# A change to a kernel

A Trainium2 kernel in Tile. Each change is traced through the code before it is run; then its result is given, and at the end why.

## The inputs

From the reference program:

~~~python
D_MODEL = 1024
BATCH = 1
SEQ = 1024
DEPTH = 2
HEAD_DIM = 64
N_MEM = 256
MEM_HEADS = 4
CROSS_WIDTH = MEM_HEADS * HEAD_DIM
MIX_WIDTH = 12 * HEAD_DIM
ATTN_WIDTH = MIX_WIDTH + CROSS_WIDTH
EPS = 1e-6
NEG = -1e30
MLA_HEADS = 12
MLA_Q_RANK = 384
MLA_KV_RANK = 256
MLA_NOPE = 64
MLA_ROPE = 32
MLA_V = 64
MLA_QK = MLA_NOPE + MLA_ROPE
ROPE_THETA = 10000.0
Q_BLOCK = 128
MLA_IN = MLA_Q_RANK + MLA_KV_RANK + MLA_ROPE + CROSS_WIDTH
SWA_Q_HEADS = 12
SWA_KV_HEADS = 4
SWA_GROUP = SWA_Q_HEADS // SWA_KV_HEADS
WINDOW = 128
SWA_IN = (SWA_Q_HEADS + 2 * SWA_KV_HEADS) * HEAD_DIM + CROSS_WIDTH
D_FF = 4 * D_MODEL
N_MLA_LAYERS = (DEPTH + 1) // 2
N_SWA_LAYERS = DEPTH // 2
kernel_name = "hybrid_mla_swa_sink_memx_sqrelu"
_drawn_inputs = setup_inputs
def setup_inputs(seed: int = 0) -> dict:
    key = jax.random.key(seed)
    ks = jax.random.split(key, 20)
    def w(k, shape, fan_in):
        return jax.random.normal(k, shape, jnp.float32) * (fan_in ** -0.5)
    def gain(k, shape):
        return 1.0 + 0.02 * jax.random.normal(k, shape, jnp.float32)
    x = jax.random.normal(ks[0], (BATCH, SEQ, D_MODEL), jnp.float32)
    mem = jax.random.normal(ks[1], (BATCH, N_MEM, D_MODEL), jnp.float32)
    offsets = jax.random.randint(ks[2], (BATCH, 1), 0, 1024, dtype=jnp.int32)
    positions = (offsets + jnp.arange(SEQ, dtype=jnp.int32)[None, :]).astype(jnp.int32)
    return {
        "x": x,
        "mem": mem,
        "positions": positions,
        "attn_norm_g": gain(ks[3], (DEPTH, D_MODEL)),
        "mlp_norm_g": gain(ks[4], (DEPTH, D_MODEL)),
        "mem_norm_g": gain(ks[5], (D_MODEL,)),
        "final_norm_g": gain(ks[6], (D_MODEL,)),
        "mla_w_in": w(ks[7], (N_MLA_LAYERS, D_MODEL, MLA_IN), D_MODEL),
        "mla_q_norm_g": gain(ks[8], (N_MLA_LAYERS, MLA_Q_RANK)),
        "mla_kv_norm_g": gain(ks[9], (N_MLA_LAYERS, MLA_KV_RANK)),
        "mla_w_uq": w(ks[10], (N_MLA_LAYERS, MLA_Q_RANK, MLA_HEADS * MLA_QK), MLA_Q_RANK),
        "mla_w_ukv": w(ks[11], (N_MLA_LAYERS, MLA_KV_RANK, MLA_HEADS * (MLA_NOPE + MLA_V)), MLA_KV_RANK),
        "swa_w_in": w(ks[12], (N_SWA_LAYERS, D_MODEL, SWA_IN), D_MODEL),
        "swa_sinks": 0.5 * jax.random.normal(ks[13], (N_SWA_LAYERS, SWA_Q_HEADS), jnp.float32),
        "w_mem_kv": w(ks[14], (DEPTH, D_MODEL, 2 * CROSS_WIDTH), D_MODEL),
        "w_o": w(ks[15], (DEPTH, ATTN_WIDTH, D_MODEL), ATTN_WIDTH),
        "mlp_w_up": w(ks[16], (DEPTH, D_MODEL, D_FF), D_MODEL),
        "mlp_w_down": w(ks[17], (DEPTH, D_FF, D_MODEL), D_FF),
    }
def setup_inputs(seed=0):
    import zlib
    import numpy as np
    out = dict(_drawn_inputs(seed))
    spreads = {}
    factors = {'attn_norm_g': 8.0,
     'mem_norm_g': 8.0,
     'final_norm_g': 20.532,
     'mla_q_norm_g': 8.0,
     'mla_kv_norm_g': 8.0,
     'swa_sinks': 161.588}
    for name, (base, spread) in spreads.items():
        noise = np.random.default_rng([zlib.crc32(name.encode()), seed]).standard_normal(out[name].shape)
        drawn = base * np.exp(spread * noise) if base else spread * noise
        out[name] = __import__('jax').numpy.asarray(drawn.astype(out[name].dtype))
    for name, factor in factors.items():
        out[name] = (out[name] * factor).astype(out[name].dtype)
    return out
~~~

## The kernel

This version passes the check below. Parts that the changes do not touch are left out, as marked.

~~~python
from contextlib import ExitStack
import numpy as np
import concourse.bass as bass
import concourse.tile as tile
from concourse import mybir
from concourse._compat import with_exitstack
F32 = mybir.dt.float32
F32R = mybir.dt.float32r
BF16 = mybir.dt.bfloat16
I32 = mybir.dt.int32
AF = mybir.ActivationFunctionType
ALU = mybir.AluOpType
AX = mybir.AxisListType.X
PSUM = bass.MemoryType.PSUM
DRAM = bass.MemoryType.DRAM
P = 128
D = 1024
S = 1024
NT = S // P
KT = D // P
FF = 4096
H = 12
EPS = 1e-6
NEG = -1e30
FAR = 1e33
QR, KVR, ROPE = 384, 256, 32
MLA_IN = 928
SWA_IN = 1536
MAGIC = 12582912.0
TWO_PI = 2.0 * np.pi
INV = [float(v) for v in (np.float32(10000.0) ** (-(np.arange(16, dtype=np.float32) * np.float32(2.0)) / np.float32(32.0))).astype(np.float32)]
SLOPES = [float(v) for v in (np.float32(2.0) ** (np.float32(-8.0) * (np.arange(12, dtype=np.float32) + np.float32(1.0)) / np.float32(12.0))).astype(np.float32)]
def parts(v, bits, n):
    out = []
    for _ in range(n):
        if v == 0.0:
            out.append(0.0)
            continue
        e = np.floor(np.log2(abs(v)))
        g = 2.0 ** (e - bits + 1)
        p = float(np.round(v / g) * g)
        out.append(p)
        v -= p
    return out
# ... lines 45 to 52 left out
):
# ... lines 54 to 57 left out
    def pool(name, side="left", space=None, bufs=1):
        kw = {"reuse_waits": "tile"}
        if space is not None:
            kw["space"] = space
        return tc.alloc_tile_pool(name=name, bufs=bufs, side=side, **kw)
    const = pool("const")
    ps_pool = pool("psum", space=PSUM)
    dram = ctx.enter_context(tc.tile_pool(name="dram", bufs=1, space=DRAM))
    def ps2(name):
        return ps_pool.tile([P, 1024], F32, tag="s", bufs=2, name=name)
    def ps1(name):
        return ps_pool.tile([P, 512], F32, tag="m", bufs=4, name=name)
    def f32(ap):
        return ap.bitcast(F32)
    def split(src, hi, lo, scale=None, lo_eng=None):
        if scale is None:
            nc.scalar.activation(hi, src, AF.Copy)
            (lo_eng or nc.vector).tensor_tensor(lo, src, f32(hi), ALU.subtract)
        else:
            nc.scalar.activation(hi, src, AF.Copy, scale=scale)
            nc.vector.scalar_tensor_tensor(lo, src, scale, f32(hi), ALU.mult, ALU.subtract)
    def mm3(ps, terms, first=True, last=True):
        n = len(terms)
        for i, (ah, al, bh, bl) in enumerate(terms):
            nc.tensor.matmul(ps, ah, bh, start=first and i == 0, stop=False)
            nc.tensor.matmul(ps, ah, bl, start=False, stop=False)
            nc.tensor.matmul(ps, al, bh, start=False, stop=last and i == n - 1)
    def mm3w(pss, terms):
        n = len(terms)
        for i, (ah, al, bs) in enumerate(terms):
            for ps, (bh, bl) in zip(pss, bs):
                nc.tensor.matmul(ps, ah, bh, start=i == 0, stop=False)
                nc.tensor.matmul(ps, ah, bl, start=False, stop=False)
            for ps, (bh, bl) in zip(pss, bs):
                nc.tensor.matmul(ps, al, bh, start=False, stop=i == n - 1)
    ident = const.tile([P, P], F32, name="ident")
    nc.gpsimd.memset(ident, 1.0)
    nc.gpsimd.affine_select(out=ident, in_=ident, compare_op=ALU.is_equal, fill=0.0, base=0, pattern=[[-1, P]], channel_multiplier=1)
    dmask = const.tile([P, P], F32, name="dmask")
    nc.gpsimd.memset(dmask, 0.0)
    nc.gpsimd.affine_select(out=dmask, in_=dmask, compare_op=ALU.is_ge, fill=NEG, base=0, pattern=[[-1, P]], channel_multiplier=1)
    eps_t = const.tile([P, 1], F32, name="eps_t")
    nc.gpsimd.memset(eps_t, EPS)
    sinks_b = const.tile([P, H], F32, name="sinks_b")
    nc.gpsimd.dma_start(out=sinks_b, in_=swa_sinks.partition_broadcast(P).rearrange("p o h -> p (o h)"))
    pos_i = const.tile([P, NT], I32, name="pos_i")
    with nc.allow_non_contiguous_dma(reason="positions, one per partition"):
        nc.gpsimd.dma_start(out=pos_i, in_=positions.rearrange("o (t p) -> p (o t)", p=P))
    def gain_b(pl, src, n, name):
        t = pl.tile([P, n], F32, name=name)
        nc.gpsimd.dma_start(out=t, in_=src.partition_broadcast(P))
        return t
    def gain_p(src, n, name):
        t = const.tile([P, n // P], F32, name=name)
        with nc.allow_non_contiguous_dma(reason="gains, one per partition"):
            nc.gpsimd.dma_start(out=t, in_=src.rearrange("(k p) -> p k", p=P))
        return t
# ... lines 115 to 120 left out
    def rstd_of(pl, src_parts, junk):
        k = len(src_parts)
        small_ct[0] += 1
        ss = pl.tile([P, 2], F32, tag="ss", bufs=4, name=f"ss{small_ct[0]}")
        rs = pl.tile([P, 2], F32, tag="rs", bufs=4, name=f"rs{small_ct[0]}")
        z = pl.tile([P, 2], F32, tag="zs", bufs=4, name=f"zs{small_ct[0]}")
# ... lines 127 to 137 left out
    def norm_y(pl, xt, name, bufs=2):
        y = pl.tile([P, D], F32, tag="y", bufs=bufs, name=f"y_{name}")
        rs = rstd_of(pl, [(xt, D)], y)
        nc.vector.tensor_scalar(y, xt, rs[:, 0:1], None, ALU.mult)
        return y
    def T_split(y, hi, lo, name):
        for a in range(0, KT, 4):
            ps = ps1(f"psT_{name}_{a}")
            for i in range(4):
                nc.tensor.transpose(ps[:, i * P : (i + 1) * P], y[:, (a + i) * P : (a + i + 1) * P], ident)
            split(ps.rearrange("p (k c) -> p k c", k=4), hi[:, a : a + 4], lo[:, a : a + 4])
    cosb = const.tile([P, NT, 16], F32, name="cosb")
    sinb = const.tile([P, NT, 16], F32, name="sinb")
    def rope_tables():
        tp = pool("ropet")
        V = nc.vector
        n = [0]
        def tmp():
            n[0] += 1
            return tp.tile([P, NT * 16], F32, name=f"rt{n[0]}")
        def rnd(src, mul):
            r = tmp()
            V.tensor_scalar(r, src, mul, MAGIC, ALU.mult, ALU.add)
            V.tensor_scalar(r, r, -MAGIC, None, ALU.add)
            return r
        def less(acc, k, c):
            V.scalar_tensor_tensor(acc, k, -c, acc, ALU.mult, ALU.add)
        def reduced(src):
            r = tmp()
            V.tensor_copy(r, src)
            k = rnd(src, 1.0 / TWO_PI)
            for c in parts(TWO_PI, 11, 4):
                less(r, k, c)
            return r
        def reduced_prod(h, c):
            k = rnd(h, c / TWO_PI)
            acc = tmp()
            V.memset(acc, 0.0)
            for pc, qc in zip(parts(c, 12, 4), parts(TWO_PI, 12, 4)):
                V.scalar_tensor_tensor(acc, h, pc, acc, ALU.mult, ALU.add)
                less(acc, k, qc)
            return acc
        posf = tp.tile([P, NT], F32, name="posf")
# ... lines 181 to 200 left out
        nc.scalar.activation(hs, th, AF.Sin, scale=0.5)
# ... lines 202 to 205 left out
    def rope(pl, src, dst, t, nh):
# ... lines 207 to 209 left out
        a = pl.tile([P, nh, 16], F32, tag="ra", bufs=2, name=f"ra{rope_ct[0]}")
        b = pl.tile([P, nh, 16], F32, tag="rb", bufs=2, name=f"rb{rope_ct[0]}")
        x1, x2 = src[:, :, 0:16], src[:, :, 16:32]
        V = nc.vector
# ... lines 214 to 221 left out
    def mem_kv(layer, kv, memT_h, memT_l, pl, wtag_bufs=3):
        wh = [pl.tile([P, KT, 256], F32R, name=f"wmh{layer}_{i}", tag=f"wmh{i}") for i in range(2)]
        wl = [pl.tile([P, KT, 256], F32R, name=f"wml{layer}_{i}", tag=f"wml{i}") for i in range(2)]
        for kt in range(KT):
            for i in range(2):
                raw = pl.tile([P, 256], F32, tag="wraw", bufs=wtag_bufs, name=f"wmr{layer}_{kt}_{i}")
# ... lines 228 to 236 left out
        for t in range(2):
# ... lines 238 to 240 left out
            split(pv, kv.v[:, t, :, 0:64], kv.v[:, t, :, 64:128])
    def dup_split(ps, kh, kl):
        nc.scalar.activation(kh[0:64], ps, AF.Copy)
        nc.scalar.activation(kh[64:128], ps, AF.Copy)
        nc.vector.tensor_tensor(kl[0:64], ps, f32(kh[0:64]), ALU.subtract)
        nc.vector.tensor_tensor(kl[64:128], ps, f32(kh[64:128]), ALU.subtract)
    def stack_split(ps, qs, scale):
        nc.scalar.activation(qs[0:64], ps, AF.Copy, scale=scale)
        nc.vector.scalar_tensor_tensor(qs[64:128], ps, scale, f32(qs[0:64]), ALU.mult, ALU.subtract)
    def add_halves(pl, ps, dst, n, name):
        tmp = pl.tile([64, 512], F32, tag="oh", bufs=2, name=f"oh_{name}")
        nc.scalar.activation(tmp[:, :n], ps[64:128, :n], AF.Copy)
        return tmp
    def pv_mm(po, terms):
        last = len(terms) - 1
        if not last:
            v_, ph, pl_, _ = terms[0]
            nc.tensor.matmul(po[0:64], v_[:, 0:64], ph, start=True, stop=False)
            nc.tensor.matmul(po[0:64], v_[:, 64:128], ph, start=False, stop=False)
            nc.tensor.matmul(po[0:64], v_[:, 0:64], pl_, start=False, stop=True)
            return
        for i, (v_, ph, pl_, c0) in enumerate(terms):
            if i:
                nc.tensor.matmul(po[0:64, c0:], v_[:, 0:64], pl_[:, c0:], start=False, stop=False)
            nc.tensor.matmul(po[:, c0:], v_, ph[:, c0:], start=i == 0, stop=i == last)
            if i == 0:
                nc.tensor.matmul(po[0:64], v_[:, 0:64], pl_, start=False, stop=False)
    def cross(layer, kv, qc, oc, pl):
        pv_, pT = {}, {}
        def c_qk(n):
            nm = f"{layer}_{n}"
            ps = ps2(f"pscx{nm}")
            for h in range(4):
                o = ps[:, h * 256 : (h + 1) * 256]
                q = qc[:, h, n * P : (n + 1) * P]
                nc.tensor.matmul(o, q, kv.kh[:, h, :], start=True, stop=False)
                nc.tensor.matmul(o, q, kv.kl[:, h, :], start=False, stop=True)
            pv_[n] = softmax4(pl, ps, nm)
        def c_T(n):
            g, b = n // 2, n % 2
            if b == 0:
                pT[g] = [pl.tile([P, 4, 2, 256], F32R, tag=f"cp{e}", bufs=1, name=f"cp{e}{layer}_{g}") for e in "hl"]
            p = pv_.pop(n)
            for j in range(2):
                pt = ps1(f"pscT{layer}_{n}_{j}")
                for i in range(4):
                    nc.tensor.transpose(pt[:, i * P : (i + 1) * P], p[:, j * 512 + i * P : j * 512 + (i + 1) * P], ident)
                for e in range(2):
                    o = [t[:, 2 * j + e, :, b * P : (b + 1) * P] for t in pT[g]]
                    split(pt[:, e * 256 : (e + 1) * 256].rearrange("p (k c) -> p k c", k=2), o[0], o[1])
        def c_pv(g):
            th, tl = pT.pop(g)
            for h in range(4):
                po = ps1(f"psco{layer}_{g}_{h}")[:, :256]
                pv_mm(po, [(kv.v[:, k, h, :], th[:, h, k, :], tl[:, h, k, :], 0) for k in range(2)])
                tmp = add_halves(pl, po, None, 256, f"c{layer}_{g}_{h}")
                r = slice((h % 2) * 64, (h % 2) * 64 + 64)
                nc.vector.tensor_tensor(oc[r, h // 2, g * 256 : (g + 1) * 256], po[0:64, :], tmp[:, :256], ALU.add)
# ... lines 299 to 305 left out
    def softmax4(pl, ps, nm):
        p = pl.tile([P, 1024], F32, tag="cp", bufs=2, name=f"cp{nm}")
        st = pl.tile([P, 12], F32, tag="cst", bufs=4, name=f"cst{nm}")
        nmx, sm, rc = st[:, 0:4], st[:, 4:8], st[:, 8:12]
        nc.vector.reduce_max(nmx, ps.rearrange("p (h k) -> p h k", h=4), axis=AX, negate=True)
        for h in range(4):
            nc.scalar.activation(p[:, h * 256 : (h + 1) * 256], ps[:, h * 256 : (h + 1) * 256], AF.Exp, bias=nmx[:, h : h + 1], accum_out=sm[:, h : h + 1])
        nc.vector.reciprocal(rc, sm)
        for h in range(4):
            nc.vector.tensor_scalar(p[:, h * 256 : (h + 1) * 256], p[:, h * 256 : (h + 1) * 256], rc[:, h : h + 1], None, ALU.mult)
        return p
    def mem_T(pl):
        mh = pl.tile([P, KT, 256], F32R, name="memTh")
        ml = pl.tile([P, KT, 256], F32R, name="memTl")
        for t in range(2):
            xt = pl.tile([P, D], F32, tag="xt", bufs=2, name=f"mem{t}")
            nc.sync.dma_start(out=xt, in_=mem[t * P : (t + 1) * P, :])
            y = norm_y(pl, xt, f"mem{t}")
            T_split(y, mh[:, :, t * P : (t + 1) * P], ml[:, :, t * P : (t + 1) * P], f"mem{t}")
        return mh, ml
    def kv_tiles(pl, layer):
        kv = MemKV()
        kv.kh = pl.tile([P, 4, 256], F32R, name=f"kmh{layer}")
        kv.kl = pl.tile([P, 4, 256], F32R, name=f"kml{layer}")
        kv.v = pl.tile([P, 2, 4, 128], F32R, name=f"vm{layer}")
        return kv
    ocp = pool("ocp")
    oc = ocp.tile([P, 2, S], F32, name="oc")
    xq = pool("xq")
    qc = xq.tile([P, 4, S], F32R, name="qc0")
    kv0 = kv_tiles(xq, 0)
    cp = pool("cp", "right")
    cTh = cp.tile([P, 5, S], F32R, name="cTh")
    cTl = cp.tile([P, 5, S], F32R, name="cTl")
    krT = cp.tile([32, S], F32, name="krT")
    pa = pool("pa")
    xts = []
    def load_x(t):
        xt = pa.tile([P, D], F32, tag="xt", bufs=2, name=f"x0_{t}")
        nc.sync.dma_start(out=xt, in_=x[t * P : (t + 1) * P, :])
        return xt
    xts = [load_x(0), load_x(1)]
    wih = pa.tile([P, KT, MLA_IN], F32R, name="wih")
    wil = pa.tile([P, KT, MLA_IN], F32R, name="wil")
    for kt in range(KT):
        raw = pa.tile([P, MLA_IN], F32, tag="wraw", bufs=2, name=f"wir{kt}")
# ... lines 352 to 354 left out
    CQC, CKR = 640, 896
    xT, cs_ = {}, {}
    def a_T(t):
        y = norm_y(pa, xts[t], f"a{t}")
        xh = pa.tile([P, KT, P], F32R, tag="xh", bufs=2, name=f"xh{t}")
        xl = pa.tile([P, KT, P], F32R, tag="xl", bufs=2, name=f"xl{t}")
        T_split(y, xh, xl, f"a{t}")
        if t + 2 < NT:
            xts.append(load_x(t + 2))
        xT[t] = (xh, xl)
    def a_in(t):
        xh, xl = xT.pop(t)
        ps = ps2(f"psin{t}")
        mm3w([ps[:, 0:512], ps[:, 512:MLA_IN]],
             [(xh[:, kt, :], xl[:, kt, :], [(wih[:, kt, 0:512], wil[:, kt, 0:512]), (wih[:, kt, 512:MLA_IN], wil[:, kt, 512:MLA_IN])]) for kt in range(KT)])
        c = pa.tile([P, MLA_IN], F32, tag="c", bufs=2, name=f"c{t}")
        rs = rstd_of(pa, [(ps[:, 0:QR], QR), (ps[:, QR : QR + KVR], KVR)], c)
        nc.vector.tensor_scalar(c[:, 0:QR], ps[:, 0:QR], rs[:, 0:1], None, ALU.mult)
        nc.vector.tensor_scalar(c[:, QR : QR + KVR], ps[:, QR : QR + KVR], rs[:, 1:2], None, ALU.mult)
        nc.scalar.activation(c[:, CQC : CQC + 256], ps[:, 672:928], AF.Copy, scale=0.125)
        rope(pa, ps[:, 640:672].rearrange("p (h c) -> p h c", h=1), c[:, CKR : CKR + 32].rearrange("p (h c) -> p h c", h=1), t, 1)
        cs_[t] = c
# ... lines 377 to 379 left out
        pt = [ps1(f"psct{t}_{i}") for i in range(2)]
# ... lines 381 to 383 left out
        pv = [q.rearrange("p (k c) -> p k c", k=4) for q in pt]
# ... lines 385 to 403 left out
    kv_d = [dram.tile([P, 1024], F32, name=f"kvd{i}") for i in range(3)]
# ... lines 405 to 409 left out
    qn = qnp.tile([P, 6, S], F32, name="qn")
    kvp = pool("kvp")
    kn = kvp.tile([P, 6, S], F32, name="kn")
    v = kvp.tile([P, NT, H * 64], F32, name="v")
    qr = kvp.tile([P, 3, S], F32, name="qr")
    krs = kvp.tile([32, S], F32, name="krs")
    nc.vector.tensor_copy(krs, krT)
    wu = pool("wu", "right")
    def wpair(k, n, name):
        return [wu.tile([P, k, n], F32R, name=f"{name}{e}") for e in "hl"]
    wqn, wqr, wkn, wkv = wpair(3, 768, "wqn"), wpair(3, 384, "wqr"), wpair(2, 768, "wkn"), wpair(2, 768, "wkv")
    def split_cols(raw, dst, kt, h0, nh, c0, w, g):
        o = [d[:, kt, h0 * w : (h0 + nh) * w].rearrange("p (h c) -> p h c", c=w) for d in dst]
        split(raw[:, :, c0 : c0 + w], o[0], o[1], scale=g[:, kt : kt + 1])
    for kt in range(2):
        for i in range(2):
            raw = wu.tile([P, 6, 128], F32, tag="wraw", bufs=2, name=f"wkr{kt}_{i}")
# ... lines 427 to 429 left out
    for kt in range(3):
        for i in range(2):
            raw = wu.tile([P, 6, 96], F32, tag="wraw", bufs=2, name=f"wqr{kt}_{i}")
# ... lines 433 to 437 left out
        ps = ps2(f"pskn{j}")
# ... lines 439 to 441 left out
        ps = ps2(f"psqn{j}")
# ... lines 443 to 445 left out
    for t in range(NT):
        sl = slice(t * P, (t + 1) * P)
        ps = ps2(f"psv{t}")
# ... lines 449 to 453 left out
        qt = wu.tile([P, 384], F32, tag="qt", bufs=2, name=f"qt{t}")
        rope(wu, pq.rearrange("p (h c) -> p h c", h=H), qt.rearrange("p (h c) -> p h c", h=H), t, H)
        pt = ps1(f"psqt{t}")[:, 0:384]
# ... lines 457 to 461 left out
    at = pool("at", "right")
    SC = float(np.float32(96.0 ** -0.5))
    def head_tiles(h):
        r = slice((h % 2) * 64, (h % 2) * 64 + 64)
        q32 = at.tile([96, S], F32, tag="q32", bufs=1, name=f"q32_{h}")
        k32 = at.tile([96, S], F32, tag="k32", bufs=1, name=f"k32_{h}")
        nc.sync.dma_start(out=q32[0:64], in_=qn[r, h // 2, :])
        nc.sync.dma_start(out=q32[64:96], in_=qr[(h % 4) * 32 : (h % 4) * 32 + 32, h // 4, :])
        nc.sync.dma_start(out=k32[0:64], in_=kn[r, h // 2, :])
        nc.sync.dma_start(out=k32[64:96], in_=krs)
        qh = at.tile([96, S], F32R, tag="qh", bufs=2, name=f"qh{h}")
        ql = at.tile([96, S], F32R, tag="ql", bufs=2, name=f"ql{h}")
        kh = at.tile([96, S], F32R, tag="kh", bufs=2, name=f"kh{h}")
        kl = at.tile([96, S], F32R, tag="kl", bufs=2, name=f"kl{h}")
        vv = at.tile([P, NT, 128], F32R, tag="vv", bufs=2, name=f"vv{h}")
        split(q32, qh, ql, lo_eng=nc.gpsimd)
        split(k32, kh, kl, lo_eng=nc.gpsimd)
        split(v[:, :, h * 64 : (h + 1) * 64], vv[:, :, 0:64], vv[:, :, 64:128], lo_eng=nc.gpsimd)
        return qh, ql, kh, kl, vv
    def qk(h, tl, i):
        qh, ql, kh, kl, _ = tl
        n = (i + 1) * P
        ps = ps2(f"pss{h}_{i}")
        qs = slice(i * P, (i + 1) * P)
        segs = [(a, min(a + 512, n)) for a in range(0, n, 512)]
        for (qq, kk, st) in ((qh, kh, 0), (qh, kl, 1), (ql, kh, 2)):
            for a, b in segs:
                nc.tensor.matmul(ps[:, a:b], qq[:, qs], kk[:, a:b], start=st == 0, stop=st == 2)
        nc.vector.tensor_tensor(ps[:, n - P : n], ps[:, n - P : n], dmask, ALU.add)
        st = at.tile([P, 4], F32, tag="st", bufs=6, name=f"st{h}_{i}")
        nc.vector.reduce_max(st[:, 0:1], ps[:, :n], axis=AX, negate=True)
        nc.vector.tensor_scalar(st[:, 1:2], st[:, 0:1], SC, None, ALU.mult)
        p = at.tile([P, S], F32, tag="p", bufs=3, name=f"p{h}_{i}")
        nc.scalar.activation(p[:, :n], ps[:, :n], AF.Exp, bias=st[:, 1:2], scale=SC, accum_out=st[:, 2:3])
        nc.vector.reciprocal(st[:, 3:4], st[:, 2:3])
        nc.vector.tensor_scalar(p[:, :n], p[:, :n], st[:, 3:4], None, ALU.mult)
        return p
    def pT_of(h, i, p, pth, ptl):
        n = i + 1
        b = (i % 2) * P
        for a in range(0, n, 4):
            w = min(4, n - a)
            pt = ps1(f"pspt{h}_{i}_{a}")
            for k in range(w):
                nc.tensor.transpose(pt[:, k * P : (k + 1) * P], p[:, (a + k) * P : (a + k + 1) * P], ident)
            split(pt[:, : w * P].rearrange("p (k c) -> p k c", k=w), pth[:, a : a + w, b : b + P], ptl[:, a : a + w, b : b + P])
    def pv(h, g, vv, pth, ptl):
        po = ps1(f"pso{h}_{g}")[:, 0:256]
        n = 2 * g + 2
        order = [0, 1] if g == 0 else [0, n - 1] + list(range(1, n - 1))
        pv_mm(po, [(vv[:, k, :], pth[:, k, :], ptl[:, k, :], P if k == n - 1 and g else 0) for k in order])
        tmp = add_halves(at, po, None, 256, f"m{h}_{g}")
        r = slice((h % 2) * 64, (h % 2) * 64 + 64)
        nc.vector.tensor_tensor(qn[r, h // 2, g * 256 : (g + 1) * 256], po[0:64, :], tmp[:, :256], ALU.add)
    units = [(h, g) for h in range(H) for g in range(4)]
    tiles = {0: head_tiles(0)}
    back = []
    for (h, g) in units:
        if g == 2 and h + 1 < H:
            tiles[h + 1] = head_tiles(h + 1)
        ps_ = [qk(h, tiles[h], 2 * g + b) for b in range(2)]
        if back:
            pv(*back.pop())
        pth = at.tile([P, NT, 256], F32R, tag="pth", bufs=2, name=f"pth{h}_{g}")
        ptl = at.tile([P, NT, 256], F32R, tag="ptl", bufs=2, name=f"ptl{h}_{g}")
        if g == 0:
            nc.gpsimd.memset(f32(pth[:, 1, 0:P]), 0.0)
            nc.gpsimd.memset(f32(ptl[:, 1, 0:P]), 0.0)
        for b in range(2):
            pT_of(h, 2 * g + b, ps_[b], pth, ptl)
        back.append((h, g, tiles[h][4], pth, ptl))
    pv(*back.pop())
    at.release()
    kvp.release()
    x1 = dram.tile([S, D], F32, name="x1")
    def wo_phase(layer, x_src, o_at, xt, xnh, xnl, wd, side):
# ... lines 538 to 540 left out
        def prep(half):
            r = []
            for j in range(4):
                raw = wd.raw.tile([P, 2, 512], F32, tag="raw", bufs=2, name=f"wor{layer}_{half}_{j}")
                nc.sync.dma_start(out=raw, in_=w_o[layer].rearrange("(k p) n -> p k n", p=P)[:, 2 * j : 2 * j + 2, half * 512 : half * 512 + 512])
                wh = wd.d.tile([P, 2, 512], F32R, tag="dh", bufs=4, name=f"woh{layer}_{half}_{j}")
                wl = wd.d.tile([P, 2, 512], F32R, tag="dl", bufs=4, name=f"wol{layer}_{half}_{j}")
                split(raw, wh, wl)
                r += [(wh[:, i, :], wl[:, i, :]) for i in range(2)]
            return r
        for half in range(2):
# ... lines 552 to 554 left out
            def o_split(t):
                r = []
                for k0 in (0, 4):
                    oh = pe.tile([P, 4, P], F32R, tag="oh4", bufs=3, name=f"oh{layer}_{half}_{t}_{k0}")
                    ol = pe.tile([P, 4, P], F32R, tag="ol4", bufs=3, name=f"ol{layer}_{half}_{t}_{k0}")
                    for src, a, b in o_at(t, k0):
                        split(src, oh[:, a:b, :], ol[:, a:b, :])
                    r += [(oh[:, i, :], ol[:, i, :]) for i in range(4)]
                os_[t] = r
            def xT_(t):
                T_split(ys.pop(t), xnh[:, :, t * P : (t + 1) * P], xnl[:, :, t * P : (t + 1) * P], f"m{layer}_{t}")
# ... lines 566 to 577 left out
    def mlp(layer, xt, xnh, xnl, wd, hp, done):
        NF = FF // P
        wu_v = mlp_w_up[layer].rearrange("(k p) f -> p k f", p=P)
        def up_w(f):
            raw = wd.raw.tile([P, KT, P], F32, tag="raw", bufs=2, name=f"wur{layer}_{f}")
            nc.sync.dma_start(out=raw, in_=wu_v[:, :, f * P : (f + 1) * P])
            nc.gpsimd.tensor_tensor(raw, raw, g_mlp[layer].unsqueeze(2).to_broadcast([P, KT, P]), ALU.mult)
            wh = wd.s.tile([P, KT, P], F32R, tag="uh", bufs=2, name=f"wuh{layer}_{f}")
            wl = wd.s.tile([P, KT, P], F32R, tag="ul", bufs=2, name=f"wul{layer}_{f}")
            split(raw, wh, wl)
            return wh, wl
        def dn_w(f):
            raw = wd.raw.tile([P, D], F32, tag="raw", bufs=2, name=f"wdr{layer}_{f}")
            nc.sync.dma_start(out=raw, in_=mlp_w_down[layer, f * P : (f + 1) * P, :])
            wh = wd.d.tile([P, D], F32R, tag="dh", bufs=4, name=f"wdh{layer}_{f}")
            wl = wd.d.tile([P, D], F32R, tag="dl", bufs=4, name=f"wdl{layer}_{f}")
            split(raw, wh, wl)
            return wh, wl
        def up(f, w):
            wh, wl = w
            hh = hp.tile([P, S], F32R, tag="hh", bufs=4, name=f"hh{layer}_{f}")
            hl = hp.tile([P, S], F32R, tag="hl", bufs=4, name=f"hl{layer}_{f}")
            for i, s in enumerate(halves):
                ps = ps1(f"psup{layer}_{f}_{i}")
                mm3(ps, [(wh[:, k, :], wl[:, k, :], xnh[:, k, s], xnl[:, k, s]) for k in range(KT)])
                r = hp.tile([P, 512], F32, tag="r", bufs=2, name=f"r{layer}_{f}_{i}")
                q = hp.tile([P, 512], F32, tag="q", bufs=2, name=f"q{layer}_{f}_{i}")
# ... lines 605 to 608 left out
            return hh, hl
        def down(c, hs, ws, last):
            for t in range(NT):
                ts = slice(t * P, (t + 1) * P)
                ps = ps2(f"psdn{layer}_{c}_{t}")
                mm3w([ps[:, s] for s in halves],
                     [(hs[i][0][:, ts], hs[i][1][:, ts], [(ws[i][0][:, s], ws[i][1][:, s]) for s in halves]) for i in range(2)])
                nc.vector.tensor_tensor(xt[:, t, :], ps, xt[:, t, :], ALU.add)
                if last:
                    done(t)
# ... lines 619 to 621 left out
        def do_up(f):
            if f + 1 < NF:
                uw[f + 1] = up_w(f + 1)
            hs[f] = up(f, uw.pop(f))
# ... lines 626 to 636 left out
    xnh = xnp.tile([P, KT, S], F32R, name="xnh0")
    xnl = xnp.tile([P, KT, S], F32R, name="xnl0")
# ... lines 639 to 641 left out
    xt0 = xp.tile([P, NT, D], F32, name="xt0")
    wd.d = pool("wdn", "right")
    def o_at0(t, k0):
        sl = slice(t * P, (t + 1) * P)
        return [(qn[:, 0:4, sl], 0, 4)] if k0 == 0 else [(qn[:, 4:6, sl], 0, 2), (oc[:, :, sl], 2, 4)]
# ... lines 647 to 650 left out
    def done0(t):
        nc.gpsimd.dma_start(out=x1[t * P : (t + 1) * P, :], in_=xt0[:, t, :])
        y = norm_y(hp, xt0[:, t, :], f"b{t}")
        T_split(y, xnh[:, :, t * P : (t + 1) * P], xnl[:, :, t * P : (t + 1) * P], f"b{t}")
# ... lines 655 to 659 left out
    qc1 = x2p.tile([P, 4, S], F32R, name="qc1")
    v1 = x2p.tile([P, NT, 4, 128], F32R, name="v1")
    kh1 = x2p.tile([P, 4, S], F32R, name="kh1")
    kl1 = x2p.tile([P, 4, S], F32R, name="kl1")
    q1 = x2p.tile([P, H, S], F32R, name="q1")
    wsv = swa_w_in[0].rearrange("(k p) f -> p k f", p=P)
    uct = [0]
    def in_w(c0, step=64):
        uct[0] += 1
        raw = wd.raw.tile([P, KT, P], F32, tag="raw", bufs=2, name=f"wsr{uct[0]}")
# ... lines 670 to 675 left out
        wh = wd.s.tile([P, KT, P], F32R, tag="uh", bufs=2, name=f"wsh{uct[0]}")
        wl = wd.s.tile([P, KT, P], F32R, tag="ul", bufs=2, name=f"wsl{uct[0]}")
        split(raw, wh, wl)
        return wh, wl
    def feat(w, sink):
        wh, wl = w
        for i, s in enumerate(halves):
            ps = ps1(f"psf{uct[0]}_{i}")
            mm3(ps, [(wh[:, k, :], wl[:, k, :], xnh[:, k, s], xnl[:, k, s]) for k in range(KT)])
            for e in range(2):
                sink(ps[e * 64 : e * 64 + 64], e, s)
# ... lines 687 to 697 left out
    for n, (c0, sink) in enumerate(jobs):
# ... lines 699 to 701 left out
        if sink == "v":
            j = (c0 - 1024) // P
            for i, s in enumerate(halves):
                ps = ps1(f"psv1_{j}_{i}")
                mm3(ps, [(w[0][:, k, :], w[1][:, k, :], xnh[:, k, s], xnl[:, k, s]) for k in range(KT)])
                vT = wd.raw.tile([P, 512], F32, tag="vT", bufs=2, name=f"vT{j}_{i}")
# ... lines 708 to 721 left out
    o1 = op.tile([P, 8, S], F32, name="o1")
    for d_, t_ in zip(kv_d, (kv1.kh.rearrange("p h c -> p (h c)"), kv1.kl.rearrange("p h c -> p (h c)"), kv1.v.rearrange("p t h c -> p (t h c)"))):
        nc.gpsimd.dma_start(out=t_, in_=d_)
    pw = pool("pw", "right")
    cross(1, kv1, qc1, o1[:, 6:8, :], pw)
    pw.release()
    pw = pool("pw2", "right")
    posb = pw.tile([P, S], I32, name="posb")
    nc.gpsimd.dma_start(out=posb, in_=positions[0].partition_broadcast(P))
    def dist_tile(n):
        k0 = max(0, n - 1) * P
        w = (n + 1) * P - k0
        di = pw.tile([P, 256], I32, tag="di", bufs=2, name=f"di{n}")
        df = pw.tile([P, 256], F32, tag="df", bufs=2, name=f"df{n}")
        nc.gpsimd.tensor_tensor(di[:, :w], pos_i[:, n : n + 1].to_broadcast([P, w]), posb[:, k0 : k0 + w], ALU.subtract)
        nc.gpsimd.tensor_copy(df[:, :w], di[:, :w])
        if n:
            nc.gpsimd.affine_select(out=df[:, 0:P], in_=df[:, 0:P], compare_op=ALU.is_gt, fill=FAR, base=0, pattern=[[1, P]], channel_multiplier=-1)
        nc.gpsimd.affine_select(out=df[:, w - P : w], in_=df[:, w - P : w], compare_op=ALU.is_ge, fill=FAR, base=0, pattern=[[-1, P]], channel_multiplier=1)
        return df, k0, w
    for n in range(NT):
        df, k0, w = dist_tile(n)
        qs = slice(n * P, (n + 1) * P)
        nk = w // P
        for g in range(4):
            nm = f"{n}_{g}"
            ps = ps2(f"psw{nm}")
            p = pw.tile([P, 3, 256], F32, tag="p", bufs=2, name=f"sp{nm}")
            st = pw.tile([P, 20], F32, tag="st", bufs=4, name=f"sst{nm}")
            mx, ng, sm, es, rc = (st[:, 4 * i : 4 * i + 3] for i in range(5))
            for e in range(3):
                h = 3 * g + e
                o = ps[:, e * 256 : e * 256 + w]
                nc.tensor.matmul(o, q1[:, h, qs], kh1[:, g, k0 : k0 + w], start=True, stop=False)
                nc.tensor.matmul(o, q1[:, h, qs], kl1[:, g, k0 : k0 + w], start=False, stop=True)
                nc.vector.scalar_tensor_tensor(p[:, e, :w], df[:, :w], -SLOPES[h], o, ALU.mult, ALU.add)
            sk = sinks_b[:, 3 * g : 3 * g + 3]
            nc.vector.reduce_max(mx, p[:, :, :w], axis=AX)
            nc.vector.tensor_tensor(mx, mx, sk, ALU.max)
            nc.vector.tensor_scalar(ng, mx, -1.0, None, ALU.mult)
            nc.vector.tensor_tensor(es, sk, mx, ALU.subtract)
            nc.scalar.activation(es, es, AF.Exp)
            for e in range(3):
                nc.scalar.activation(p[:, e, :w], p[:, e, :w], AF.Exp, bias=ng[:, e : e + 1], accum_out=sm[:, e : e + 1])
            nc.vector.tensor_tensor(sm, sm, es, ALU.add)
            nc.vector.reciprocal(rc, sm)
            nc.gpsimd.tensor_tensor(p[:, :, :w], p[:, :, :w], rc.unsqueeze(2).to_broadcast([P, 3, w]), ALU.mult)
            pth = pw.tile([P, 2, 384], F32R, tag="pth", bufs=2, name=f"sph{nm}")
            ptl = pw.tile([P, 2, 384], F32R, tag="ptl", bufs=2, name=f"spl{nm}")
            for k in range(nk):
                pt = ps1(f"pswt{nm}_{k}")[:, 0:384]
                for e in range(3):
                    nc.tensor.transpose(pt[:, e * P : (e + 1) * P], p[:, e, k * P : (k + 1) * P], ident)
                split(pt, pth[:, k, :], ptl[:, k, :])
            po = ps1(f"pswo{nm}")[:, 0:384]
            pv_mm(po, [(v1[:, k0 // P + k, g, :], pth[:, k, :], ptl[:, k, :], 0) for k in range(nk)])
            tmp = add_halves(pw, po, None, 384, f"w{nm}") if n else None
            for e in range(3):
                h = 3 * g + e
                r = slice((h % 2) * 64, (h % 2) * 64 + 64)
                if n:
                    nc.vector.tensor_tensor(o1[r, h // 2, qs], po[0:64, e * P : (e + 1) * P], tmp[:, e * P : (e + 1) * P], ALU.add)
                else:
                    nc.vector.tensor_copy(o1[r, h // 2, qs], po[0:64, e * P : (e + 1) * P])
# ... lines 786 to 789 left out
    xnh = xnp.tile([P, KT, S], F32R, name="xnh1")
    xnl = xnp.tile([P, KT, S], F32R, name="xnl1")
# ... lines 792 to 794 left out
    xt1 = xp.tile([P, NT, D], F32, name="xt1")
# ... lines 796 to 800 left out
    def done1(t):
        y = hp.tile([P, D], F32, tag="y", bufs=2, name=f"yf{t}")
        rs = rstd_of(hp, [(xt1[:, t, :], D)], y)
        nc.vector.scalar_tensor_tensor(y, xt1[:, t, :], rs[:, 0:1], gf, ALU.mult, ALU.mult)
        nc.sync.dma_start(out=out[t * P : (t + 1) * P, :], in_=y)
# ... lines 806 to 813 left out
_INS = ['x', 'mem', 'positions', 'attn_norm_g', 'mlp_norm_g', 'mem_norm_g', 'final_norm_g',
        'mla_w_in', 'mla_q_norm_g', 'mla_kv_norm_g', 'mla_w_uq', 'mla_w_ukv',
        'swa_w_in', 'swa_sinks', 'w_mem_kv', 'w_o', 'mlp_w_up', 'mlp_w_down']
_OUTS = [((1, 1024, 1024), 'float32')]
def kernel(**inputs):
# ... lines 819 to 825 left out
    for name in _INS:
        a = _np.ascontiguousarray(inputs[name])
        arrays[f"in_{name}_dram"] = a
        args.append(nc.dram_tensor(f"in_{name}_dram", a.shape, _mybir.dt.from_np(a.dtype), kind="ExternalInput").ap())
    for i, (shape, dtype) in enumerate(_OUTS):
        dt = _mybir.dt.from_np(_np.dtype(dtype))
        args.append(nc.dram_tensor(f"out_{i}_dram", shape, dt, kind="ExternalOutput").ap())
# ... lines 833 to 838 left out
~~~

## The check

Each version is built for the chip and then run in the instruction-level simulator with its race detector on. The run must end, and the outputs must be finite and agree with the reference within bounds. A version can fail by a data race, a semaphore race, a deadlock, NaN or inf, wrong values, a read of memory that it has not written, or a refusal by the build. The simulator fills memory that was never written with NaN and refuses most reads of bytes that still belong to an earlier tile. Tile gives a tile its slot at its first write; tiles of one tag take their slots in the order in which the code first writes them, while other ready work may be reordered; a deadlock over slots is found when the kernel is built.

## Change 1, to the kernel above

~~~diff
--- before.py
+++ after.py
@@ -461,6 +461,17 @@
     cp.release()
     at = pool("at", "right")
     SC = float(np.float32(96.0 ** -0.5))
+    bufs_ = []
+    for i in range(3):
+        bufs_.append([at.tile([97, S], F32R, name=f"{n}{i}") for n in ("qh", "ql", "kh", "kl")])
+        nc.gpsimd.memset(f32(bufs_[i][2][96:97]), 1.0)
+        nc.gpsimd.memset(f32(bufs_[i][3][96:97]), 0.0)
+    vbufs = []
+    for i in range(2):
+        vb = (at.tile([P, NT, 128], F32R, name=f"vh{i}"), at.tile([P, NT, 64], F32R, name=f"vl{i}"), at.tile([P, NT, 128], F32, name=f"vf{i}"))
+        nc.gpsimd.memset(f32(vb[0][:, :, 64:128]), 1.0)
+        nc.gpsimd.memset(vb[2][:, :, 64:128], 1.0)
+        vbufs.append(vb)
     def head_tiles(h):
         r = slice((h % 2) * 64, (h % 2) * 64 + 64)
         q32 = at.tile([96, S], F32, tag="q32", bufs=1, name=f"q32_{h}")
@@ -469,68 +480,109 @@
         nc.sync.dma_start(out=q32[64:96], in_=qr[(h % 4) * 32 : (h % 4) * 32 + 32, h // 4, :])
         nc.sync.dma_start(out=k32[0:64], in_=kn[r, h // 2, :])
         nc.sync.dma_start(out=k32[64:96], in_=krs)
-        qh = at.tile([96, S], F32R, tag="qh", bufs=2, name=f"qh{h}")
-        ql = at.tile([96, S], F32R, tag="ql", bufs=2, name=f"ql{h}")
-        kh = at.tile([96, S], F32R, tag="kh", bufs=2, name=f"kh{h}")
-        kl = at.tile([96, S], F32R, tag="kl", bufs=2, name=f"kl{h}")
-        vv = at.tile([P, NT, 128], F32R, tag="vv", bufs=2, name=f"vv{h}")
-        split(q32, qh, ql, lo_eng=nc.gpsimd)
-        split(k32, kh, kl, lo_eng=nc.gpsimd)
-        split(v[:, :, h * 64 : (h + 1) * 64], vv[:, :, 0:64], vv[:, :, 64:128], lo_eng=nc.gpsimd)
-        return qh, ql, kh, kl, vv
-    def qk(h, tl, i):
-        qh, ql, kh, kl, _ = tl
+        qh, ql, kh, kl = bufs_[h % 3]
+        split(q32, qh[0:96], ql[0:96], lo_eng=nc.gpsimd)
+        split(k32, kh[0:96], kl[0:96], lo_eng=nc.gpsimd)
+    def v_tiles(h):
+        vh, vl, vf = vbufs[h % 2]
+        src = v[:, :, h * 64 : (h + 1) * 64]
+        nc.scalar.activation(vh[:, :, 0:64], src, AF.Copy)
+        nc.gpsimd.tensor_tensor(vl, src, f32(vh[:, :, 0:64]), ALU.subtract)
+        nc.vector.tensor_copy(vf[:, :, 0:64], src)
+    m8s = {}
+    def row_max(h, i):
+        if i == 0:
+            m8s[h] = at.tile([P, NT], F32, tag="m8", bufs=2, name=f"m8_{h}")
+        qh, ql, kh, kl = bufs_[h % 3]
         n = (i + 1) * P
-        ps = ps2(f"pss{h}_{i}")
-        qs = slice(i * P, (i + 1) * P)
-        segs = [(a, min(a + 512, n)) for a in range(0, n, 512)]
-        for (qq, kk, st) in ((qh, kh, 0), (qh, kl, 1), (ql, kh, 2)):
-            for a, b in segs:
-                nc.tensor.matmul(ps[:, a:b], qq[:, qs], kk[:, a:b], start=st == 0, stop=st == 2)
+        ps = ps2(f"psx{h}_{i}")
+        for a in range(0, n, 512):
+            b = min(a + 512, n)
+            nc.tensor.matmul(ps[:, a:b], qh[0:96, i * P : (i + 1) * P], kh[0:96, a:b], start=True, stop=True)
         nc.vector.tensor_tensor(ps[:, n - P : n], ps[:, n - P : n], dmask, ALU.add)
-        st = at.tile([P, 4], F32, tag="st", bufs=6, name=f"st{h}_{i}")
-        nc.vector.reduce_max(st[:, 0:1], ps[:, :n], axis=AX, negate=True)
-        nc.vector.tensor_scalar(st[:, 1:2], st[:, 0:1], SC, None, ALU.mult)
-        p = at.tile([P, S], F32, tag="p", bufs=3, name=f"p{h}_{i}")
-        nc.scalar.activation(p[:, :n], ps[:, :n], AF.Exp, bias=st[:, 1:2], scale=SC, accum_out=st[:, 2:3])
-        nc.vector.reciprocal(st[:, 3:4], st[:, 2:3])
-        nc.vector.tensor_scalar(p[:, :n], p[:, :n], st[:, 3:4], None, ALU.mult)
-        return p
-    def pT_of(h, i, p, pth, ptl):
-        n = i + 1
-        b = (i % 2) * P
-        for a in range(0, n, 4):
-            w = min(4, n - a)
-            pt = ps1(f"pspt{h}_{i}_{a}")
-            for k in range(w):
-                nc.tensor.transpose(pt[:, k * P : (k + 1) * P], p[:, (a + k) * P : (a + k + 1) * P], ident)
-            split(pt[:, : w * P].rearrange("p (k c) -> p k c", k=w), pth[:, a : a + w, b : b + P], ptl[:, a : a + w, b : b + P])
-    def pv(h, g, vv, pth, ptl):
-        po = ps1(f"pso{h}_{g}")[:, 0:256]
-        n = 2 * g + 2
-        order = [0, 1] if g == 0 else [0, n - 1] + list(range(1, n - 1))
-        pv_mm(po, [(vv[:, k, :], pth[:, k, :], ptl[:, k, :], P if k == n - 1 and g else 0) for k in order])
-        tmp = add_halves(at, po, None, 256, f"m{h}_{g}")
-        r = slice((h % 2) * 64, (h % 2) * 64 + 64)
-        nc.vector.tensor_tensor(qn[r, h // 2, g * 256 : (g + 1) * 256], po[0:64, :], tmp[:, :256], ALU.add)
-    units = [(h, g) for h in range(H) for g in range(4)]
-    tiles = {0: head_tiles(0)}
-    back = []
-    for (h, g) in units:
-        if g == 2 and h + 1 < H:
-            tiles[h + 1] = head_tiles(h + 1)
-        ps_ = [qk(h, tiles[h], 2 * g + b) for b in range(2)]
-        if back:
-            pv(*back.pop())
-        pth = at.tile([P, NT, 256], F32R, tag="pth", bufs=2, name=f"pth{h}_{g}")
-        ptl = at.tile([P, NT, 256], F32R, tag="ptl", bufs=2, name=f"ptl{h}_{g}")
-        if g == 0:
-            nc.gpsimd.memset(f32(pth[:, 1, 0:P]), 0.0)
-            nc.gpsimd.memset(f32(ptl[:, 1, 0:P]), 0.0)
-        for b in range(2):
-            pT_of(h, 2 * g + b, ps_[b], pth, ptl)
-        back.append((h, g, tiles[h][4], pth, ptl))
-    pv(*back.pop())
+        nc.vector.reduce_max(m8s[h][:, i : i + 1], ps[:, :n], axis=AX, negate=True)
+    def max_row(h):
+        qh, ql, kh, kl = bufs_[h % 3]
+        pt = ps1(f"psxt{h}")[0:8, 0:P]
+        nc.tensor.transpose(pt, m8s.pop(h), ident)
+        mh = at.tile([8, P], F32R, tag="mh", bufs=2, name=f"mh{h}")
+        ml = at.tile([8, P], F32R, tag="ml", bufs=2, name=f"ml{h}")
+        split(pt, mh, ml)
+        nc.sync.dma_start(out=f32(qh[96:97, :]), in_=f32(mh))
+        nc.sync.dma_start(out=f32(ql[96:97, :]), in_=f32(ml))
+    blocks = [(0, k) for k in range(4)] + [(1, k) for k in (0, 4, 5, 6, 7, 1, 2, 3)]
+    WHOLE = {(1, k) for k in range(8)}
+    probs, po_ = {}, {}
+    def scores(h, G, k):
+        qh, ql, kh, kl = bufs_[h % 3]
+        c0 = max(0, k - 4 * G) * P
+        ks = slice(k * P, (k + 1) * P)
+        qs = slice(G * 512 + c0, G * 512 + 512)
+        ps = ps1(f"pss{h}_{G}_{k}")[:, c0:]
+        nc.tensor.matmul(ps, kh[:, ks], qh[:, qs], start=True, stop=False)
+        nc.tensor.matmul(ps, kh[:, ks], ql[:, qs], start=False, stop=False)
+        nc.tensor.matmul(ps, kl[:, ks], qh[:, qs], start=False, stop=True)
+        p = at.tile([P, 512], F32, tag="p", bufs=5, name=f"p{h}_{G}_{k}")
+        nc.scalar.activation(p[:, c0:], ps, AF.Exp, scale=SC)
+        if k >= 4 * G:
+            nc.gpsimd.affine_select(out=p[:, c0 : c0 + P], in_=p[:, c0 : c0 + P], compare_op=ALU.is_ge, fill=0.0, base=0, pattern=[[1, P]], channel_multiplier=-1)
+        if (G, k) in WHOLE:
+            probs[(h, G, k)] = (p,)
+            return
+        ph = at.tile([P, 512], F32R, tag="ph", bufs=4, name=f"ph{h}_{G}_{k}")
+        pl = at.tile([P, 512], F32R, tag="pl", bufs=4, name=f"pl{h}_{G}_{k}")
+        split(p[:, c0:], ph[:, c0:], pl[:, c0:])
+        probs[(h, G, k)] = (ph, pl)
+    def values(h, G, k):
+        vh, vl, vf = vbufs[h % 2]
+        c0 = max(0, k - 4 * G) * P
+        order = [b[1] for b in blocks if b[0] == G]
+        first, last = k == order[0], k == order[-1]
+        if first:
+            po_[G] = ps1(f"pso{h}_{G}")
+        po = po_[G]
+        pr = probs.pop((h, G, k))
+        if len(pr) == 1:
+            nc.tensor.matmul(po[:, c0:], vf[:, k, :], pr[0][:, c0:], start=first, stop=last)
+        else:
+            ph, pl = pr
+            nc.tensor.matmul(po[:, c0:], vh[:, k, :], ph[:, c0:], start=first, stop=False)
+            nc.tensor.matmul(po[0:64, c0:], vl[:, k, :], ph[:, c0:], start=False, stop=False)
+            if first and G == 0:
+                probs["late"] = pl
+            else:
+                nc.tensor.matmul(po[:, c0:], vh[:, k, :], pl[:, c0:], start=False, stop=last and G == 1)
+            if last and G == 0:
+                nc.tensor.matmul(po, vh[:, 0, :], probs.pop("late"), start=False, stop=True)
+        if last:
+            tmp = at.tile([64, 512], F32, tag="rc", bufs=2, name=f"rc{h}_{G}")
+            nc.vector.reciprocal(tmp, po[64:128])
+            r = slice((h % 2) * 64, (h % 2) * 64 + 64)
+            nc.vector.tensor_tensor(qn[r, h // 2, G * 512 : (G + 1) * 512], po[0:64], tmp, ALU.mult)
+    head_tiles(0)
+    v_tiles(0)
+    head_tiles(1)
+    for i in range(NT):
+        row_max(0, i)
+    max_row(0)
+    LV = 2
+    seq = [(h,) + b for h in range(H) for b in blocks]
+    for n in range(len(seq) + LV):
+        if n < len(seq):
+            h, G, k = seq[n]
+            j = n % len(blocks)
+            scores(h, G, k)
+            if h + 1 < H:
+                if j < NT:
+                    row_max(h + 1, j)
+                if j == NT:
+                    max_row(h + 1)
+                if j == 6:
+                    v_tiles(h + 1)
+            if j == 2 and h + 2 < H:
+                head_tiles(h + 2)
+        if n >= LV:
+            values(*seq[n - LV])
     at.release()
     kvp.release()
     x1 = dram.tile([S, D], F32, name="x1")
@@ -739,50 +791,70 @@
             nc.gpsimd.affine_select(out=df[:, 0:P], in_=df[:, 0:P], compare_op=ALU.is_gt, fill=FAR, base=0, pattern=[[1, P]], channel_multiplier=-1)
         nc.gpsimd.affine_select(out=df[:, w - P : w], in_=df[:, w - P : w], compare_op=ALU.is_ge, fill=FAR, base=0, pattern=[[-1, P]], channel_multiplier=1)
         return df, k0, w
-    for n in range(NT):
-        df, k0, w = dist_tile(n)
+    dts, sps, spT = {}, {}, {}
+    def s_qk(n, g):
+        if g == 0:
+            dts[n] = dist_tile(n)
+        df, k0, w = dts[n]
         qs = slice(n * P, (n + 1) * P)
-        nk = w // P
-        for g in range(4):
-            nm = f"{n}_{g}"
-            ps = ps2(f"psw{nm}")
-            p = pw.tile([P, 3, 256], F32, tag="p", bufs=2, name=f"sp{nm}")
-            st = pw.tile([P, 20], F32, tag="st", bufs=4, name=f"sst{nm}")
-            mx, ng, sm, es, rc = (st[:, 4 * i : 4 * i + 3] for i in range(5))
+        nm = f"{n}_{g}"
+        ps = ps2(f"psw{nm}")
+        p = pw.tile([P, 3, 256], F32, tag="p", bufs=4, name=f"sp{nm}")
+        st = pw.tile([P, 20], F32, tag="st", bufs=6, name=f"sst{nm}")
+        mx, ng, sm, es, rc = (st[:, 4 * i : 4 * i + 3] for i in range(5))
+        for e in range(3):
+            h = 3 * g + e
+            o = ps[:, e * 256 : e * 256 + w]
+            nc.tensor.matmul(o, q1[:, h, qs], kh1[:, g, k0 : k0 + w], start=True, stop=False)
+            nc.tensor.matmul(o, q1[:, h, qs], kl1[:, g, k0 : k0 + w], start=False, stop=True)
+            nc.vector.scalar_tensor_tensor(p[:, e, :w], df[:, :w], -SLOPES[h], o, ALU.mult, ALU.add)
+        sk = sinks_b[:, 3 * g : 3 * g + 3]
+        nc.vector.reduce_max(mx, p[:, :, :w], axis=AX)
+        nc.vector.tensor_tensor(mx, mx, sk, ALU.max)
+        nc.vector.tensor_scalar(ng, mx, -1.0, None, ALU.mult)
+        nc.vector.tensor_tensor(es, sk, mx, ALU.subtract)
+        nc.scalar.activation(es, es, AF.Exp)
+        for e in range(3):
+            nc.scalar.activation(p[:, e, :w], p[:, e, :w], AF.Exp, bias=ng[:, e : e + 1], accum_out=sm[:, e : e + 1])
+        nc.vector.tensor_tensor(sm, sm, es, ALU.add)
+        nc.vector.reciprocal(rc, sm)
+        nc.gpsimd.tensor_tensor(p[:, :, :w], p[:, :, :w], rc.unsqueeze(2).to_broadcast([P, 3, w]), ALU.mult)
+        sps[(n, g)] = p
+    def s_T(n, g):
+        nm = f"{n}_{g}"
+        p = sps.pop((n, g))
+        w = dts[n][2]
+        pth = pw.tile([P, 2, 384], F32R, tag="pth", bufs=2, name=f"sph{nm}")
+        ptl = pw.tile([P, 2, 384], F32R, tag="ptl", bufs=2, name=f"spl{nm}")
+        for k in range(w // P):
+            pt = ps1(f"pswt{nm}_{k}")[:, 0:384]
             for e in range(3):
-                h = 3 * g + e
-                o = ps[:, e * 256 : e * 256 + w]
-                nc.tensor.matmul(o, q1[:, h, qs], kh1[:, g, k0 : k0 + w], start=True, stop=False)
-                nc.tensor.matmul(o, q1[:, h, qs], kl1[:, g, k0 : k0 + w], start=False, stop=True)
-                nc.vector.scalar_tensor_tensor(p[:, e, :w], df[:, :w], -SLOPES[h], o, ALU.mult, ALU.add)
-            sk = sinks_b[:, 3 * g : 3 * g + 3]
-            nc.vector.reduce_max(mx, p[:, :, :w], axis=AX)
-            nc.vector.tensor_tensor(mx, mx, sk, ALU.max)
-            nc.vector.tensor_scalar(ng, mx, -1.0, None, ALU.mult)
-            nc.vector.tensor_tensor(es, sk, mx, ALU.subtract)
-            nc.scalar.activation(es, es, AF.Exp)
-            for e in range(3):
-                nc.scalar.activation(p[:, e, :w], p[:, e, :w], AF.Exp, bias=ng[:, e : e + 1], accum_out=sm[:, e : e + 1])
-            nc.vector.tensor_tensor(sm, sm, es, ALU.add)
-            nc.vector.reciprocal(rc, sm)
-            nc.gpsimd.tensor_tensor(p[:, :, :w], p[:, :, :w], rc.unsqueeze(2).to_broadcast([P, 3, w]), ALU.mult)
-            pth = pw.tile([P, 2, 384], F32R, tag="pth", bufs=2, name=f"sph{nm}")
-            ptl = pw.tile([P, 2, 384], F32R, tag="ptl", bufs=2, name=f"spl{nm}")
-            for k in range(nk):
-                pt = ps1(f"pswt{nm}_{k}")[:, 0:384]
-                for e in range(3):
-                    nc.tensor.transpose(pt[:, e * P : (e + 1) * P], p[:, e, k * P : (k + 1) * P], ident)
-                split(pt, pth[:, k, :], ptl[:, k, :])
-            po = ps1(f"pswo{nm}")[:, 0:384]
-            pv_mm(po, [(v1[:, k0 // P + k, g, :], pth[:, k, :], ptl[:, k, :], 0) for k in range(nk)])
-            tmp = add_halves(pw, po, None, 384, f"w{nm}") if n else None
-            for e in range(3):
-                h = 3 * g + e
-                r = slice((h % 2) * 64, (h % 2) * 64 + 64)
-                if n:
-                    nc.vector.tensor_tensor(o1[r, h // 2, qs], po[0:64, e * P : (e + 1) * P], tmp[:, e * P : (e + 1) * P], ALU.add)
-                else:
-                    nc.vector.tensor_copy(o1[r, h // 2, qs], po[0:64, e * P : (e + 1) * P])
+                nc.tensor.transpose(pt[:, e * P : (e + 1) * P], p[:, e, k * P : (k + 1) * P], ident)
+            split(pt, pth[:, k, :], ptl[:, k, :])
+        spT[(n, g)] = (pth, ptl)
+    def s_pv(n, g):
+        nm = f"{n}_{g}"
+        pth, ptl = spT.pop((n, g))
+        _, k0, w = dts[n]
+        qs = slice(n * P, (n + 1) * P)
+        po = ps1(f"pswo{nm}")[:, 0:384]
+        pv_mm(po, [(v1[:, k0 // P + k, g, :], pth[:, k, :], ptl[:, k, :], 0) for k in range(w // P)])
+        tmp = add_halves(pw, po, None, 384, f"w{nm}") if n else None
+        for e in range(3):
+            h = 3 * g + e
+            r = slice((h % 2) * 64, (h % 2) * 64 + 64)
+            if n:
+                nc.vector.tensor_tensor(o1[r, h // 2, qs], po[0:64, e * P : (e + 1) * P], tmp[:, e * P : (e + 1) * P], ALU.add)
+            else:
+                nc.vector.tensor_copy(o1[r, h // 2, qs], po[0:64, e * P : (e + 1) * P])
+    su = [(n, g) for n in range(NT) for g in range(4)]
+    for k in range(len(su) + 3):
+        if k < len(su):
+            s_qk(*su[k])
+        if 0 <= k - 3 < len(su):
+            s_pv(*su[k - 3])
+        if 0 <= k - 2 < len(su):
+            s_T(*su[k - 2])
     pw.release()
     kv1p.release()
     x2p.release()
~~~

### Trace

1. Hunks in order.
   - Setup in `at`: three sets of `[97, S]` tiles `qh/ql/kh/kl`, with row 96 of `kh` set to 1.0 and of `kl` to 0.0; two sets `vh/vl/vf` with ones in columns 64:128 of `vh` and `vf`.
   - `head_tiles`, `v_tiles`: these fill the fixed buffers, indexed `h % 3` and `h % 2`.
   - `row_max`, `max_row`: negated row maxima go to `m8` `[P, 8]`, through a transpose (tag `m`) to `mh/ml` `[8, P]`, and by DMA to row 96 of `qh/ql`.
   - `scores`, `values`: keys on partitions, tag `m` PSUM; `p` bufs 5, `ph/pl` bufs 4, `rc` bufs 2. The mask is applied after Exp.
   - Driver: 12 blocks per head, values lagging by 2.
   - SWA: the same body cut into `s_qk`, `s_T`, `s_pv`; `p` bufs 4, `st` bufs 6.

2. Buffer reuse by head. At h=0, j=2, `head_tiles(2)` fills set 2, which is new. At h=1, j=2, `head_tiles(3)` fills set 0, whose last readers `scores(0,1,3)` are already emitted. `head_tiles(11)` is emitted at h=9+1=10's predecessor, which needs correcting: `h + 2 = 11` gives h=9. It fills set 2, last used by head 8, whose scores are over. `v_tiles(h+1)` at j=6 overwrites the set of h-1, whose final `values` is emitted at j=1. Tile tracks these as ordinary WAR dependencies. Closed.

3. Who writes row 96 before its first read? `kh[96]` and `kl[96]` come from the memsets, and later splits write only `kh[0:96]`. `qh[96]` and `ql[96]` come from the two DMAs in `max_row(h)`. For head 0 that call precedes the loop. For head h+1 it runs at j=8, before block 0 of h+1. `m8` has columns 0..7 written at j=0..7, and `max_row` at j=8 reads all of them. `row_max` reads only `qh[0:96]`. The DMA maps `[8,128]` to `[1,1024]`, both 1024 elements in row-major order, so element i*128+c lands on query i*128+c. Whether the builder accepts the unequal shapes is not shown. The memset starts at partition 96, a quadrant start.

4. Score algebra. Three matmuls add `kh*qh + kh*ql + kl*qh`. Row 96 gives 1·mh + 1·ml + 0·mh = -max. `scale=SC` then gives SC·(s - max), as before. The maximum comes from the hi parts alone, a small shift which cancels between numerator and the ones-columns sum. Closed for allowed pairs: the exponent is about 0 or below.

5. What of disallowed pairs? `scores` runs
   `nc.scalar.activation(p[:, c0:], ps, AF.Exp, scale=SC)`
   over the whole diagonal block, and only afterwards `affine_select(... fill=0.0 ...)`. The subtracted maximum was taken after `dmask` was added, thus over keys at or before the query. Query 0 subtracts only its own score. Does a future key exceed it by more than fp32 Exp can hold, about 88.7?
   Magnitudes: `mla_q_norm_g` and `mla_kv_norm_g` are scaled by 8, so after unit-variance projections q and k_nope entries have spread about 8. The rope key comes from x with `attn_norm_g` times 8, also about 8. The dot product over 96 terms has spread 64·sqrt(96), about 627. Times SC (0.102) that is about 64. The difference of two scores has spread about 90.
   For query 0 against 127 future keys in block (0,0), a difference above 88.7 is about one in six per key, before fixing query 0's own score. Over 12 heads and the first few queries of each, overflow is practically certain. The causal maximum of later queries is higher, yet early queries suffice. Exp therefore writes +inf into `p` on the way.

6. Does the inf reach an output? The select keeps column c and partition p where c - p >= 0, and replaces the rest by 0.0. In block k of group G, c0 = (k-4G)·128, so columns c0..c0+127 are exactly the diagonal block and later columns are all allowed. Every overflowed cell is replaced, if the select is a true select. The output may thus be finite, but the inf stands in SBUF between the Exp and the select, and the select reads it. The prior version added -1e30 before Exp and never made an inf.

7. PSUM accumulation. G=0: k=0 starts with `start=True` over 512 columns and 128 partitions; k=1..3 add to `po[:, c0:]`; `probs["late"]` holds `pl` of k=0, wholly written since c0=0, and closes the group. G=1: k=0 starts over the full width, then 4..7, then 1..3 (full width) with `stop` at k=3. Each accumulator has its own bank. Tag `m` has 4 slots: one long-lived `po`, the others for scores and the transpose, all of which are freed by Exp or split. `late` takes one of 4 `pl` slots; blocks k=1..3 take the other three and the next request is the next head's. No cycle. `p` at lag 2 needs about 3 of 5.

8. Operands. `vf` and `pr[0]` are both F32; `vh`, `ph`, `vl`, `pl` all F32R. GpSimd touches only SBUF: `affine_select` on `p`, subtract on `v`. `reciprocal(tmp, po[64:128])` reads PSUM on VectorE, which may. The final multiply has one PSUM input only, within the limit of one PSUM tensor input given by the Trainium skill's "PSUM — Partial Sum Buffer".

9. Space during `at`, bytes per partition: q32/k32 8192, sets 49152, v sets 20480, m8 64, mh/ml 2048, p 10240, ph/pl 16384, rc 4096, total 110656. `kvp`: 24576 + 24576 + 12288 + 4096 = 65536. `qn` 24576, `oc` 8192. Sum 208960. Printed constants are about 2.2 KB, and the small gains some hundreds more: near 211.4 KB against about 208 KiB, the figure in "SBUF — State Buffer". It seems to fit by about 1.5 KB; left-out releases and constants keep this from being final.

10. SWA. At step k: `s_qk(k)`, `s_pv(k-3)`, `s_T(k-2)`. `s_T` of a unit is emitted one step before its `s_pv`. `pth` has 2 slots and about one live. `p` lives over 3 units with 4 slots. `df` is read only in `s_qk`, since `s_T` and `s_pv` take only `w` and `k0`; 2 slots are enough. The last trips k=32..34 drain units 29..31. The maximum still covers masked scores and sinks before Exp, so nothing overflows.

11. Weighing. Ordering, slots and accumulation close. The space is tight but appears to fit. The one fault that follows from the numbers is step 5: unmasked Exp over future keys with score spread near 64 overflows in the first diagonal block. The check counts inf on the way, so the forecast is a stop on non-finite data at that Exp or the select reading it. The remaining chance of passing rests on the select hiding every inf.

Verdict before the run: it produces NaN or inf (chance of passing: 21 in 100).

### Result

The version produced NaN or inf.

~~~text
NonfiniteError: dt.float32@pss0_0_0_2845_set:[[512, 128], [1, 512]]_acted has 51 nonfinite elements, 0.07781982421875%
~~~

## Trying a fix

Step 5 found it: `pss0_0_0` is the [128, 512] PSUM tile of `scores(0, 0, 0)`, `_acted` marks its Exp, and 51 of 65536 elements are 0.0778%. The diagonal block must be bounded before Exp; a clamp there serves every diagonal block and takes no tile.

~~~diff
--- before.py
+++ after.py
@@ -523,4 +523,6 @@
         nc.tensor.matmul(ps, kh[:, ks], ql[:, qs], start=False, stop=False)
         nc.tensor.matmul(ps, kl[:, ks], qh[:, qs], start=False, stop=True)
+        if k >= 4 * G:
+            nc.vector.tensor_scalar(ps[:, 0:P], ps[:, 0:P], 256.0, None, ALU.min)
         p = at.tile([P, 512], F32, tag="p", bufs=5, name=f"p{h}_{G}_{k}")
         nc.scalar.activation(p[:, c0:], ps, AF.Exp, scale=SC)
~~~

On the diagonal the exponent is now at most 256 times 0.102, about 26, so Exp stays finite, and the select then replaces every future key by 0.0. Allowed scores sit near or below zero and are not changed by the clamp. No space is added, and the build has already accepted the pools. What remains is a fault further on: the row copy of the maxima, accuracy, or the recut sliding-window part. None is visible, so passing is likely. Chance of passing: 83 in 100.

The patched version passed the check.

The pass confirms that bounding the diagonal block before Exp removes the fault, and it closes the remaining doubts on the row copy and accuracy; the patched version was not run on a chip. The patch cures: no infinity is made, and the select still writes the zeros. It gives up no part of the change, and adds one VectorE pass over PSUM for each diagonal block. The printed code shows no second place to mend.

## Why change 1 failed

The deciding rule is the check's: an activation's result may not be nonfinite, even where a later instruction replaces it. The message shows it, since the run stopped at the Exp's result, before the select. The original kernel was protected by adding `dmask` before both its maximum and its Exp.

On a chip, harm is unlikely (not run). By the select's pattern and `fill=0.0`, every overflowed cell is replaced before `split` or any matmul reads it.

The trace in hindsight. The forecast before the run was right. Step 5 decided it, and step 6 correctly separated a finite output from an inf on the way. The result settles step 11's doubt whether the check stops before the select hides the inf: it stops at the Exp.

The space sum of step 9 recounts to 208960 bytes and rests on left-out releases and gains. The failing version was built and ran as far as that Exp, which settles the fit. The patched version adds no tile. Its pass also settles step 3's doubt about the `[8, P]` to `[1, S]` DMA.

To carry over. When a causal mask moves from before an Exp to after it, check whether the subtracted maximum still bounds the masked cells. If it covers allowed keys only, work out from the input scales whether a masked score, after the scale, can exceed it by about 88.
